# A change to a kernel

A Trainium2 kernel in Tile. Each change is traced through the code before it is run; then its result is given, and at the end why.

## The inputs

From the reference program:

~~~python
D_MODEL = 1024
BATCH = 1
SEQ = 256
DEPTH = 4
GRID_W = 64
CTX_LEN = 256
N_MIXERS = 4
N_GM = (DEPTH + 3) // 4
N_AT = (DEPTH + 2) // 4
N_HY = (DEPTH + 1) // 4
N_SSD = DEPTH // 4
NORM_EPS = 1e-6
FFN_HIDDEN = -(-8 * D_MODEL // (3 * 256)) * 256
GM_CHUNK = 128
GM_WIDTH = 2 * D_MODEL
GM_GROUPS = 8
AT_HEAD_DIM = 64
AT_Q_HEADS = D_MODEL // AT_HEAD_DIM
AT_KV_HEADS = 4
AT_Q_BLOCK = 128
ROPE_THETA = 10000.0
HY_ORDER = 2
HY_SHORT = 3
HY_BANDS = 16
HY_EMB = 1 + 2 * HY_BANDS
HY_FILT_W = 64
HY_FILT_OUT = 2 * (HY_ORDER - 1) * D_MODEL
HY_TARGET = 1e-2
HY_FAST_PCT = 0.3
HY_SLOW_PCT = 1.5
HY_MAX_DECAY = math.log(HY_TARGET) / HY_FAST_PCT
HY_MIN_DECAY = math.log(HY_TARGET) / HY_SLOW_PCT
SSD_INNER = 2 * D_MODEL
SSD_HEAD_DIM = 64
SSD_HEADS = SSD_INNER // SSD_HEAD_DIM
SSD_GROUPS = 4
SSD_STATE = 128
SSD_CONV = 3
SSD_CHUNK = 128
SSD_CONV_DIM = SSD_INNER + 2 * SSD_GROUPS * SSD_STATE
SSD_PROJ = SSD_INNER + SSD_CONV_DIM + 2 * SSD_HEADS
F32 = jnp.float32
~~~

The reference program's inputs, by name, type and shape:

~~~text
x: float32 [1, 256, 1024]
c: float32 [1, 1024]
ctx: float32 [1, 256, 1024]
c_ctx: float32 [1024]
norm1_g: float32 [4, 1024]
norm2_g: float32 [4, 1024]
mod_w: float32 [4, 1024, 6144]
mod_b: float32 [4, 6144]
ffn_w_in: float32 [4, 1024, 5632]
ffn_w_out: float32 [4, 2816, 1024]
final_g: float32 [1024]
gm_w_in: float32 [1, 1024, 4096]
gm_ln_g: float32 [1, 2048]
gm_ln_b: float32 [1, 2048]
gm_ws: float32 [1, 8, 128, 128]
gm_bs: float32 [1, 8, 128]
gm_w_out: float32 [1, 2048, 1024]
at_w_qkv: float32 [1, 1024, 1536]
at_q_g: float32 [1, 64]
at_k_g: float32 [1, 64]
at_w_out: float32 [1, 1024, 1024]
hy_w_in: float32 [1, 1024, 3072]
hy_conv_w: float32 [1, 3, 3072]
hy_conv_b: float32 [1, 3072]
hy_filt_w1: float32 [1, 33, 64]
hy_filt_b1: float32 [1, 64]
hy_filt_w2: float32 [1, 64, 64]
hy_filt_b2: float32 [1, 64]
hy_filt_w3: float32 [1, 64, 2048]
hy_filt_freq: float32 [1, 64]
hy_skip: float32 [1, 1024]
hy_w_out: float32 [1, 1024, 1024]
ssd_w_in: float32 [1, 1024, 5184]
ssd_conv_w: float32 [1, 3, 3072]
ssd_conv_b: float32 [1, 3072]
ssd_a_log: float32 [1, 2, 32]
ssd_dt_bias: float32 [1, 2, 32]
ssd_d_skip: float32 [1, 32]
ssd_norm_g: float32 [1, 2048]
ssd_w_out: float32 [1, 2048, 1024]
~~~

## The kernel

This version passes the check below. Parts that the changes do not touch are left out, as marked.

~~~python
import math
import numpy as np
import concourse.bass as bass
import concourse.tile as tile
from concourse import mybir
F32 = mybir.dt.float32
BF16 = mybir.dt.bfloat16
F32R = mybir.dt.float32r
I32 = mybir.dt.int32
AF = mybir.ActivationFunctionType
ALU = mybir.AluOpType
AX = mybir.AxisListType
P = 128
D = 1024
KT = D // P
SEQ = 256
CTX = 256
T = SEQ + CTX
DEPTH = 4
EPS = 1e-6
FFN = 2816
FT = FFN // P
GW = 2048
HEADS, KVH, HD = 16, 4, 64
SI = 2048
SG, SN, SH = 4, 128, 32
AHEAD = 100
LAG = 3
class Trunk:
    def __init__(self, tc, I, stack):
        self.tc, self.nc, self.I = tc, tc.nc, I
        nc = self.nc
        E = stack.enter_context
        self.cp = E(tc.tile_pool(name="consts", bufs=1))
        self.xp = E(tc.tile_pool(name="xres", bufs=1))
        self.wp = E(tc.tile_pool(name="wring", bufs=3))
        self.mp_guard = tc.tile_pool(name="modw", bufs=3, side="right")
        self.mp = self.mp_guard.__enter__()
        self.hp = E(tc.tile_pool(name="hmod", bufs=1))
        self.tp = E(tc.tile_pool(name="tmp", bufs=2))
        self.dp = E(tc.tile_pool(name="dram", bufs=1, space=bass.MemoryType.DRAM))
        self.spec = self.dp.tile([2, P, 2, 2, 512], F32, name="spec")
        self.pm = E(tc.tile_pool(name="pmm", bufs=8, space=bass.MemoryType.PSUM))
        self.modT, self.G = {}, {}
        self.soon, self.R, self.H, self.rest = [], None, None, None
        self.fill(iter(()), 0.0)
    def tmp(self, cols=T, dt=F32, tag="t", bufs=4):
        return self.tp.tile([P, cols], dt, tag=tag, bufs=bufs, name=tag)
    def psum(self):
        return self.pm.tile([P, 512], F32, tag="mm", name="mm")
    def load(self, name, shape, pool=None, tag=None):
        t = (pool or self.cp).tile(list(shape), F32, tag=tag or name, name=name)
        (self.nc.gpsimd if pool else self.nc.sync).dma_start(t, self.I[name])
        return t
    def setup(self):
        nc = self.nc
        cs = self.load("cT", [P, KT, 2])
        self.ident = self.load("ident", [P, P])
        self.ones = self.cp.tile([P, P], F32, tag="ones", name="ones")
        nc.vector.memset(self.ones, 1.0)
        self.cst = self.cp.tile([P, KT, 32], F32, tag="cst", name="cst")
        nc.vector.memset(self.cst, 0.0)
        nc.scalar.activation(self.cst[:, :, 0:2], cs, AF.Silu)
    def setup_x(self):
        self.x = []
        for k in range(KT):
            t = self.xp.tile([P, T], F32, tag=f"x{k}", name=f"x{k}")
            self.nc.sync.dma_start(t, self.I["xT"][k])
            self.x.append(t)
        self.modb = self.load("modb", [P, DEPTH, 48, 2])
        self.ng = self.load("ng", [P, DEPTH, 2, KT, 2])
        self.fg = self.load("fg", [P, KT])
    def setup_c(self):
        nc = self.nc
        self.cbc = self.mp.tile([P, 2, D], F32, tag="cbc", name="cbc", bufs=1)
        for v in range(2):
            for h in range(2):
                ps = self.psum()
                for j in range(4):
                    nc.tensor.matmul(ps[:, j * P:(j + 1) * P],
                                     self.cst[:, 4 * h + j, v:v + 1].to_broadcast([P, P]), self.ident,
                                     start=True, stop=True)
                nc.scalar.copy(self.cbc[:, v, h * 512:(h + 1) * 512], ps)
    def mod_tiles(self, i):
        if i not in self.modT:
            self.modT[i] = self.cp.tile([P, 48, 2], F32, tag="modT", name="modT", bufs=2)
            self.G[i] = self.cp.tile([P, 2, KT, 2], F32, tag="modG", name="modG", bufs=2)
        return self.modT[i], self.G[i]
    def mod_gain(self, i, n):
        m, g = self.mod_tiles(i)
        v = 32 if n else 8
        self.nc.vector.scalar_tensor_tensor(g[:, n], m[:, v:v + 8, :], 1.0, self.ng[:, i, n], ALU.add, ALU.mult)
    def mod_weights(self, pool):
        self.wm = {}
        for kt in range(KT):
            for h in range(2):
                src = self.I["modw0"][kt, h]
                if kt < 4:
                    w = pool.tile([P, 1024], F32, tag="wm0", name="wm0", bufs=8)
                    self.nc.sync.dma_start(w, src)
                    w = [w[:, :512], w[:, 512:]]
                else:
                    w = [self.hp.tile([P, 512], F32, tag=f"h{e}{2 * (kt - 4) + h}", name="wm0") for e in "hl"]
                    for j in range(2):
                        self.nc.sync.dma_start(w[j], src[:, j * 512:(j + 1) * 512])
                self.wm[kt, h] = w
                yield
    def mod_first(self):
        nc = self.nc
        m, g = self.mod_tiles(0)
        ps = self.psum()
        for kt in range(KT):
            for h in range(2):
                for jj in range(2):
                    j = 2 * h + jj
                    nc.tensor.matmul(ps[32 * j:32 * j + 32, :], self.cst[:, kt, :], self.wm[kt, h][jj],
                                     start=(kt == 0), stop=(kt == KT - 1))
                yield
        s = self.tmp(tag="sq", bufs=3)
        nc.scalar.copy(s, ps)
        pt = self.psum()
# ... lines 122 to 125 left out
            pt.rearrange("p (b j v) -> p j b v", b=4, j=4)[:, :, :, 0:2],
            self.modb[:, 0, 0:16, :].rearrange("p (j b) v -> p j b v", j=4), ALU.add)
        self.mod_gain(0, 0)
    def start(self, pool):
        self.setup()
        self.setup_c()
        filters, weights, first = self.filters(pool), self.mod_weights(pool), self.mod_first()
        run = lambda gen, n: [next(gen, None) for _ in range(n)]
        run(filters, 1)
        run(weights, 2)
        run(filters, 2)
        run(weights, 3)
        self.setup_x()
        run(weights, 11)
        run(first, 5)
        for n in range(5, 16):
            run(first, 1)
            if n == 15:
                r = self.rstd_rows(self.x, T, D, pool=False)
            if n > 7:
                run(filters, 1)
        with self.tc.high_priority(AHEAD):
            run(first, 1)
            self.R = self.rstd_cast(r, T)
        self.H = self.normed(0, 0)
        run(filters, 20)
    def mod(self, i, feats=range(48)):
        nc = self.nc
        m, g = self.mod_tiles(i)
        for f in feats:
            w = self.mp.tile([P, D], F32, tag="wmod", name="wmod", bufs=2)
            nc.sync.dma_start(w, self.I["modwT"][i, f])
            for v in range(2):
                u = self.mp.tile([P, D], BF16, tag="modu", name="modu", bufs=1)
                nc.vector.scalar_tensor_tensor(u, w, 1.0, self.cbc[:, v], ALU.mult, ALU.mult, accum_out=m[:, f, v:v + 1])
                if v == 1 and f % 8 == 7:
                    s = slice(f - 7, f + 1)
                    nc.vector.tensor_tensor(m[:, s], m[:, s], self.modb[:, i, s], ALU.add)
                    if f in (15, 39):
                        self.mod_gain(i, f // 32)
                yield
    def fill(self, steps, rate):
        self.filler, self.rate, self.credit = steps, rate, 0.0
    def fill_rest(self):
        for _ in self.filler:
            pass
    def mod_done(self):
        self.mp_guard.__exit__(None, None, None)
    def vec(self, i, v):
        return self.modT[i][:, v * 8:(v + 1) * 8, :]
    def rsqrt(self, m):
        nc = self.nc
        n = m.shape[-1]
        y = self.tp.tile([P, 2, 32], F32, tag="rs", name="rs", bufs=4)
        t, q = y[:, 0, :n], y[:, 1, :n]
        nc.vector.tensor_scalar(t.bitcast(I32), m.bitcast(I32), 1, None, ALU.logical_shift_right)
        nc.vector.tensor_scalar(t.bitcast(I32), t.bitcast(I32), -1, 0x5F3759DF, ALU.mult, ALU.add)
        for _ in range(3):
            nc.vector.tensor_tensor(q, t, t, ALU.mult)
            nc.vector.scalar_tensor_tensor(q, m, -0.5, q, ALU.mult, ALU.mult)
            nc.vector.scalar_tensor_tensor(t, q, 1.5, t, ALU.add, ALU.mult)
        return t
    def rstd_rows(self, tiles, n, count, pool=True):
        nc = self.nc
        for k, t in enumerate(tiles):
            sq = self.tmp(tag="sq", bufs=3)[:, :n]
            nc.scalar.activation(sq, t, AF.Square)
            left = len(tiles) - 1 - k
            if k == 0:
                acc = sq
            elif left:
                new = self.tmp(tag="sqa", bufs=1)[:, :n] if k == 1 else acc
                (nc.gpsimd if pool and left > 1 else nc.vector).tensor_tensor(new, acc, sq, ALU.add)
                acc = new
        return self.rstd_sums(acc, sq, count)
    def rstd_sums(self, acc, sq, count):
        nc = self.nc
        ps = self.psum()
        nt = sq.shape[-1] // P
        m = self.tp.tile([P, 2, 4], F32, tag="ms", name="ms", bufs=2)[:, :, :nt]
        for c, src in ((0, acc), (4, sq)):
            for t in range(nt):
                nc.tensor.matmul(ps[:, c + t:c + t + 1], src[:, t * P:(t + 1) * P], self.ones[:, 0:1], start=True, stop=True)
            if c == 0:
                nc.vector.tensor_scalar(m[:, 0], ps[:, :nt], 1.0 / count, EPS, ALU.mult, ALU.add)
# ... lines 211 to 213 left out
    def rstd_cast(self, r, n):
        R = []
        for t in range(n // P):
            if t % 2 == 0:
                R.append(self.psum()[:, :256])
            self.nc.tensor.matmul(R[-1][:, t % 2 * P:(t % 2 + 1) * P], r[:, t:t + 1].to_broadcast([P, P]), self.ident,
                                  start=True, stop=True)
        return R
    def rstd(self, tiles, n, count):
        return self.rstd_cast(self.rstd_rows(tiles, n, count), n)
    def normed(self, i, which, c0=0, c1=T):
        if self.H:
            H, self.H = self.H, None
            return H
        R, self.R = self.R or self.rstd([x[:, c0:c1] for x in self.x], c1 - c0, D), None
        H = self.hmod()
        for k in range(KT):
            for s in range(c0 // 256, c1 // 256):
                self.modulate(i, which, H[k], k, s, R[s - c0 // 256])
        return H
    def hmod(self):
        return [[self.hp.tile([P, T], F32R, tag=f"h{e}{k}", name=f"h{e}{k}") for e in "hl"] for k in range(KT)]
    def modulate(self, i, which, h, k, s, r):
        nc = self.nc
        c = slice(s * 256, s * 256 + 256)
        b, g = self.vec(i, 3 * which)[:, k, s:s + 1], self.G[i][:, which, k, s:s + 1]
        x, hi, lo = [a[:, c] for a in (self.x[k], *h)]
        t = self.tmp(tag="t")[:, :256]
        if k % 2 == 0:
            nc.vector.scalar_tensor_tensor(t, x, g, r, ALU.mult, ALU.mult)
            nc.scalar.activation(hi, t, AF.Identity, bias=b)
            nc.vector.scalar_tensor_tensor(lo, t, b, hi.bitcast(F32), ALU.add, ALU.subtract)
        else:
            nc.vector.tensor_tensor(t, x, r, ALU.mult)
            nc.scalar.activation(hi, t, AF.Identity, bias=b, scale=g)
            nc.scalar.activation(t, t, AF.Identity, bias=b, scale=g)
            nc.gpsimd.tensor_tensor(lo, t, hi.bitcast(F32), ALU.subtract)
    def split(self, hi, lo, src):
        self.nc.scalar.copy(hi, src)
        return self.nc.vector.tensor_tensor(lo, src, hi.bitcast(F32), ALU.subtract)
    def wpiece(self, aps, cols, into=None):
        nc = self.nc
        n = len(aps) * cols
        with self.tc.high_priority(AHEAD):
            raw = self.wp.tile([P, 1024], F32, tag="raw", name="raw")
            for j, ap in enumerate(aps):
                nc.sync.dma_start(raw[:, j * cols:(j + 1) * cols], ap)
            his, los = into or [[self.wp.tile([P, 1024], F32R, tag=t, name=t, bufs=2)] for t in ("whi", "wlo")]
            wd = his[0].shape[-1]
            for j in range(0, n, wd):
                e = min(n, j + wd)
                ins = self.split(his[j // wd][:, :e - j], los[j // wd][:, :e - j], raw[:, j:e])
        self.credit += self.rate
        with self.tc.issue_after(ins.ins):
# ... lines 268 to 271 left out
    def mm3(self, out, sh, sl, mh, ml, start, stop):
        nc = self.nc
        nc.tensor.matmul(out, sh, mh, start=start, stop=False)
        nc.tensor.matmul(out, sh, ml, start=False, stop=False)
        nc.tensor.matmul(out, sl, mh, start=False, stop=stop)
    def later(self, steps):
        self.soon.append(steps)
    def run_later(self, now=None):
        if now is None:
            now, self.soon = self.soon, []
        for g in now:
            if next(g, self) is not self:
                self.soon.append(g)
    def flush(self):
        while self.soon:
            self.run_later()
    def gemm(self, w, nk, groups, rhs, n, evac, mts=2, ps=None, ks=None, lead=False, first=False):
        ks = ks or range(nk)
        groups = list(groups)
        for gs in [groups[:2]] * lead + [[g] for g in groups[2 * lead:]]:
            kc = 1024 // (mts * P * len(gs))
            pg = ps or [self.psum() for _ in range(mts * len(gs))]
            for k0 in range(ks[0], ks[-1] + 1, kc):
# ... lines 295 to 297 left out
                R = [rhs(k0 + kk) for kk in range(kn)]
# ... lines 299 to 347 left out
        ps = [self.psum() for _ in range(4)]
# ... lines 349 to 362 left out
    def tail(self, i, v, w, nk, groups, halves, rhs, nxt, spare, H=None, mts=2):
# ... lines 364 to 366 left out
        def early(g, ps):
            res(g, ps)
            for k in range(g * mts, (g + 1) * mts):
                sq = self.tmp(tag="sq", bufs=3) if k else acc
                nc.scalar.activation(sq, self.x[k], AF.Square)
                if k:
                    nc.gpsimd.tensor_tensor(acc, acc, sq, ALU.add)
# ... lines 374 to 377 left out
        held, ps, sqs, R = {}, {}, {}, {}
        half = lambda s: slice(s * 256, s * 256 + 256)
        def load(j):
            g, k0 = pieces[j]
            cols = min(kc, nk - k0) * mts * P
            held[j] = self.wpiece([w[g][:, k0 * mts * P:k0 * mts * P + cols]], cols,
                                  spare[j // 2 % 2] if j % 2 else None)
# ... lines 385 to 400 left out
        def rstd(s):
            R[s] = self.rstd_sums(acc[:, half(s)], sqs[s], D)
        def cast(s):
            R[s] = self.rstd_cast(R[s], 256)[0]
        def modulate(s, ks):
            for k in ks:
                self.modulate(*nxt, H[k], k, s, R[s])
        def rest():
            rstd(1)
            yield
            cast(1)
            modulate(1, range(KT))
            yield
# ... lines 414 to 423 left out
        H = H or self.hmod()
# ... lines 425 to 428 left out
    def residual(self, i, v, c0, c1):
        nc = self.nc
        gate = self.vec(i, v)
        def evac(g, ps):
            for m in range(len(ps)):
                k = len(ps) * g + m
                for s in range(2):
                    a, b = max(c0, s * 256), min(c1, s * 256 + 256)
                    if a < b:
                        nc.vector.scalar_tensor_tensor(self.x[k][:, a:b], ps[m][:, a - c0:b - c0],
                                                       gate[:, k, s:s + 1], self.x[k][:, a:b], ALU.mult, ALU.add)
        return evac
    def gmlp(self, i):
        nc = self.nc
        GC, NG = 4, 8
        with self.tc.tile_pool(name="gmlp", bufs=1, reuse_waits="tile") as gp:
# ... lines 445 to 448 left out
            bs = gp.tile([P, NG, P], F32, tag="bs", name="bs")
            nc.gpsimd.dma_start(bs, self.I["gm_bs"].partition_broadcast(P))
            H = self.normed(i, 0)
            V = [gp.tile([P, GW], F32, tag=f"v{t}", name=f"v{t}") for t in range(4)]
            st = [gp.tile([P, 4, 6], F32, tag=f"st{t}", name=f"st{t}") for t in range(4)]
            def evac_v(c, ps):
                for t in range(4):
                    s = V[t][:, c * 512:(c + 1) * 512]
                    nc.scalar.activation(s, ps[t], AF.Gelu)
                    nc.vector.bn_stats(st[t][:, c, :], s)
                if c == 0:
                    self.fill(self.mod(i, range(16, 48)), 2.5)
            rs = gp.tile([P, NG, P], F32, tag="rs", name="rs")
            def row_sums():
                for j in range(2):
                    ps = self.psum()
                    nc.tensor.matmul(ps, self.ones, wsT[:, 4 * j:4 * j + 4, :].rearrange("p a b -> p (a b)"),
                                     start=True, stop=True)
                    nc.scalar.copy(rs[:, 4 * j:4 * j + 4, :].rearrange("p a b -> p (a b)"), ps)
                yield
            self.later(row_sums())
            self.gemm_tok(self.I["gm_wv"], KT, range(4), H, range(4), evac_v)
            for t in range(4):
                mv = gp.tile([P, 2], F32, tag="mv", name="mv", bufs=2)
# ... lines 473 to 478 left out
            Y = []
            U = {}
            def mix(c):
# ... lines 482 to 486 left out
                tb = gp.tile([P, P], F32, tag="tb", name="tb", bufs=2)
# ... lines 488 to 495 left out
            def evac_u(g, ps):
                for m in range(2):
                    c = 2 * g + m
                    U[c] = gp.tile([P, T], F32, tag=f"u{c}", name=f"u{c}")
                    nc.scalar.activation(U[c], ps[m], AF.Gelu)
                while len(Y) < min(2 * g, (0, 1, 3, 5, 8, 10, 12, 14)[g]):
                    mix(len(Y))
# ... lines 503 to 506 left out
            Z = [[self.hp.tile([P, T], F32R, tag=f"h{e}{k}", name=f"y{e}{k}") for e in "hl"] for k in range(8)]
            for j in range(2):
                quad = [gp.tile([P, 4, T], F32R, tag=f"v{2 * j + e}", name=f"z{j}{e}") for e in range(2)]
# ... lines 510 to 513 left out
            spare = [[[gp.tile([P, T], F32R, tag=f"u{4 * j + 2 * e + n}", name="spare") for n in range(2)]
                      for e in range(2)] for j in range(2)]
            self.tail(i, 2, self.I["gm_wo"], 16, [0], [1], lambda k: Z[k], (i, 1), spare, mts=4)
    def attn(self, i):
        nc = self.nc
        H = self.normed(i, 0)
        with self.tc.tile_pool(name="attn", bufs=1, reuse_waits="tile") as ap:
            A = lambda shape, tag, dt=F32, bufs=1: ap.tile(shape, dt, tag=tag, name=tag, bufs=bufs)
# ... lines 522 to 537 left out
            V = [[A([P, 2 * KVH + 1, HD], f"v{a}{t}", F32R) for a in "hl"] for t in range(4)]
# ... lines 539 to 542 left out
            def sums(m, ps, nh):
                sq = self.tmp(tag="sq", bufs=3)[:, :nh * HD]
                nc.scalar.activation(sq, ps, AF.Square)
                nc.vector.tensor_reduce(m, sq.rearrange("p (h d) -> p h d", h=nh), AX.X, ALU.add)
# ... lines 547 to 586 left out
            def rstd(m):
                nc.vector.tensor_scalar(m, m, 1.0 / HD, EPS, ALU.mult, ALU.add)
                return self.rsqrt(m.rearrange("p h t -> p (h t)")).rearrange("p (h t) -> p h t", t=4)
            def queries(c):
                m = A([P, 8, 4], "m4", bufs=2)
                held = []
                place = [[[self.mp.tile([P, D], F32R, tag="wmod", name="wq", bufs=2)] for _ in range(2)],
# ... lines 594 to 610 left out
            def turn_q(c, t, rot):
                cols = slice(t * P, (t + 1) * P)
                pt = self.psum()
                for j in range(4):
                    nc.tensor.transpose(pt[:, j * P:(j + 1) * P], rot[:, j * P:(j + 1) * P], self.ident)
                p4 = pt.rearrange("p (h t) -> p h t", h=4)
                for o in range(2):
                    u, w = slice(64 * o, 64 * o + 64), slice(64 - 64 * o, 128 - 64 * o)
                    q = qT[2 * c + o][:, :, cols]
                    nc.scalar.copy(q[u], p4[u])
                    nc.vector.tensor_tensor(q[w], p4[u], q[u].bitcast(F32), ALU.subtract)
                yield
            def turn_k(kd):
                for t in range(4):
                    pt = self.psum()
                    cols = slice(t * P, (t + 1) * P)
                    for j in range(KVH):
                        nc.tensor.transpose(pt[:, j * P:(j + 1) * P], kd[t][:, j * P:(j + 1) * P], self.ident)
                    self.split(kT[0][:, :, cols], kT[1][:, :, cols], pt.rearrange("p (h t) -> p h t", h=KVH))
                yield
            O = []
            def scores(h):
# ... lines 633 to 638 left out
                for t in range(4):
# ... lines 640 to 643 left out
                    nc.tensor.matmul(p, qq, kl[:, :n], start=False, stop=True)
                    ps.append(p)
                nc.vector.tensor_reduce(m[:, 0, 0:2], pc.rearrange("p (t k) -> p t k", t=2), AX.X, ALU.max)
                for t in (2, 3):
# ... lines 648 to 650 left out
                raw = self.wp.tile([P, 1024], F32, tag="raw", name="raw")
                for t in range(4):
                    p = A([P, 256], "p256", bufs=6) if t < 2 else raw[:, (t - 2) * T:(t - 1) * T]
                    nc.scalar.activation(p, ps[t], AF.Exp, bias=m[:, 1, t:t + 1], scale=sc[:, t:t + 1],
                                         accum_out=m[:, 2, t:t + 1])
                    out.append(p)
                nc.vector.reciprocal(m[:, 3], m[:, 2])
                for t in range(4):
                    if t == 3:
                        nc.vector.tensor_scalar(out[t], out[t], m[:, 3, t:t + 1], None, ALU.mult)
                    else:
                        nc.gpsimd.tensor_tensor(out[t], out[t], m[:, 3, t:t + 1].to_broadcast(out[t].shape), ALU.mult)
                return out
            pieces = ((0, 0, 2, (0, 1)), (1, 0, 4, (2, 3)), (1, 2, 4, (2, 3)))
            def turn(p, piece, h, l):
                _, k0, _, ts = piece
                pt = self.psum()
                for j in range(4):
                    k = k0 + j // 2
                    nc.tensor.transpose(pt[:, j * P:(j + 1) * P], p[ts[j % 2]][:, k * P:(k + 1) * P], self.ident)
                self.split(h, l, pt)
                return h, l
            def values(h, ps, piece, xh, xl):
                s, k0, k1, _ = piece
                o = h % 2
                for k in (k0, k0 + 1):
                    w = 2 * (h // 4) + 1 - o
                    vh, vl = [v[:, w:w + 2].rearrange("p a d -> p (a d)") for v in V[k]]
                    c = slice((k - k0) * 256, (k - k0) * 256 + 256)
                    self.mm3(ps[s][:, :256], vh, vl, xh[:, c], xl[:, c], o == 0 and k == 0, o == 1 and k == k1 - 1)
            S, X = {}, {}
            queue = lambda n: A([P, 4, T], f"q{n}", F32R)
# ... lines 683 to 688 left out
            for h in range(2, HEADS + 3):
# ... lines 690 to 693 left out
                tn, vl = h - 2, h - 3
                if vl >= 0 and vl % 2 == 0:
                    ps = [self.psum(), self.psum()]
                if 0 <= tn < HEADS:
                    bufs = [(A([P, T], "pth", F32R, 2), A([P, T], "ptl", F32R, 2))]
                    hl = [self.wp.tile([P, 1024], F32R, tag=n, name=n, bufs=2) for n in ("whi", "wlo")]
                    bufs += [[x[:, n * T:(n + 1) * T] for x in hl] for n in range(2)]
                for n, piece in enumerate(pieces):
                    if vl >= 0:
                        values(vl, ps, piece, *X.pop((vl, n)))
                    if 0 <= tn < HEADS:
                        X[tn, n] = turn(S[tn], piece, *bufs[n])
                if vl > 0 and vl % 2 == 1:
                    j = vl // 2
                    O.append((self.hp.tile([P, T], F32R, tag=f"hh{j}", name=f"oh{j}"),
                              self.hp.tile([P, T], F32R, tag=f"hl{j}", name=f"ol{j}")))
                    for a in range(2):
                        c = slice(a * 256, a * 256 + 256)
                        self.split(O[j][0][:, c], O[j][1][:, c], ps[a][:, :256])
            self.tail(i, 2, self.I["at_wo"], KT, [0, 1], [2, 3], lambda k: O[k], (i, 1), spare(0))
    def dwconv(self, out, ps, w, b, streams):
        nc = self.nc
        nc.scalar.activation(out, ps, AF.Identity, bias=b, scale=w[:, 1:2])
        o = out.rearrange("p (s t) -> p s t", s=streams)
        x = ps.rearrange("p (s t) -> p s t", s=streams)
        nc.vector.scalar_tensor_tensor(o[:, :, 1:], x[:, :, :255], w[:, 0:1], o[:, :, 1:], ALU.mult, ALU.add)
        nc.vector.scalar_tensor_tensor(o[:, :, :255], x[:, :, 1:], w[:, 2:3], o[:, :, :255], ALU.mult, ALU.add)
    def sine(self, out, ps, bias, freq, pool):
        nc = self.nc
        a = pool.tile([64, SEQ], F32, tag="sa", name="sa")
        k = pool.tile([64, SEQ], F32, tag="sk", name="sk")
        nc.vector.tensor_scalar(a, ps, bias, freq, ALU.add, ALU.mult)
        nc.vector.tensor_scalar(k, a, 1.0 / (2.0 * math.pi), 12582912.0, ALU.mult, ALU.add)
        nc.vector.tensor_scalar(k, k, -12582912.0, None, ALU.add)
        nc.vector.scalar_tensor_tensor(a, k, -6.28125, a, ALU.mult, ALU.add)
        nc.vector.scalar_tensor_tensor(a, k, -(2.0 * math.pi - 6.28125), a, ALU.mult, ALU.add)
        nc.vector.tensor_scalar(a, a, 3.1415925, -3.1415925, ALU.min, ALU.max)
        nc.scalar.activation(out, a, AF.Sin)
    def tables(self, pool, name, tag):
        raw = self.wp.tile([P, 1024], F32, tag="raw", name="raw")[:, :512]
        self.nc.sync.dma_start(raw, self.I[name])
        hl = [pool.tile([P, 512], F32R, tag=f"{tag}{e}", name=f"{tag}{e}") for e in "hl"]
        self.split(hl[0], hl[1], raw)
        return [a.rearrange("p (a b c) -> p a b c", a=2, b=2) for a in hl]
    def dft(self, F, c, src):
        out = []
        for p in range(2):
            ps = self.psum()
            self.mm3(ps, F[0][:, p, c], F[1][:, p, c], src[p][0], src[p][1], True, True)
            out.append(ps)
        return out
    def filters(self, pf):
        nc, I = self.nc, self.I
        ft = pf.tile([33, SEQ], F32, tag="ft", name="ft")
        w1 = pf.tile([33, 64], F32, tag="w1", name="w1")
        w2 = pf.tile([64, 64], F32, tag="w2", name="w2")
        w3 = pf.tile([64, 2 * D], F32, tag="w3", name="w3")
        fv = pf.tile([64, 3], F32, tag="fv", name="fv")
        tm = pf.tile([P, 2], F32, tag="tm", name="tm")
        sk = pf.tile([1, D], F32, tag="sk_", name="sk_")
        dl = self.wp.tile([P, D], F32, tag="raw", name="raw")
        dec = pf.tile([P, 2, D], F32, tag="dec", name="dec")
        for t, n in ((ft, "hy_ft"), (w1, "hy_w1"), (w2, "hy_w2"), (fv, "hy_fv"), (tm, "hy_tm"), (sk, "hy_sk")):
            nc.sync.dma_start(t, I[n])
        nc.gpsimd.dma_start(dl, I["hy_dl"].partition_broadcast(P))
        h1 = pf.tile([64, SEQ], F32, tag="h1", name="h1")
        h2 = pf.tile([64, SEQ], F32, tag="h2", name="h2")
        ps = self.psum()
        nc.tensor.matmul(ps[:64, :SEQ], w1, ft, start=True, stop=True)
        self.sine(h1, ps[:64, :SEQ], fv[:, 0:1], fv[:, 2:3], pf)
        yield
        nc.sync.dma_start(w3, I["hy_w3"])
        ps = self.psum()
        nc.tensor.matmul(ps[:64, :SEQ], w2, h1, start=True, stop=True)
        self.sine(h2, ps[:64, :SEQ], fv[:, 1:2], fv[:, 2:3], pf)
        yield
        for tt in range(2):
            nc.scalar.activation(dec[:, tt], dl, AF.Exp, scale=tm[:, tt:tt + 1])
        F = self.tables(pf, "hy_F", "F")
        yield
        for c in range(2):
            cc = slice(c * 512, c * 512 + 512)
            taps = []
            for tt in range(2):
                kk = []
                for d in range(2):
                    ps = self.psum()
                    nc.tensor.matmul(ps, h2[:, tt * P:(tt + 1) * P], w3[:, d * D + c * 512:d * D + c * 512 + 512],
                                     start=True, stop=True)
                    k = pf.tile([P, 512], F32, tag=f"k{d}", name=f"k{d}")
                    nc.vector.tensor_tensor(k, ps, dec[:, tt, cc], ALU.mult)
                    if tt == 0 and d == 0:
                        nc.vector.tensor_tensor(k[0:1, :], k[0:1, :], sk[:, cc], ALU.add)
                    if tt == 0 and d == 1:
                        nc.gpsimd.memset(k[0:1, :], 0.0)
                    kk.append(k)
                two = []
                for n, op in enumerate((ALU.add, ALU.subtract)):
                    ks = self.tmp(tag="t")
                    nc.gpsimd.tensor_tensor(ks, kk[0], kk[1], op)
                    hl = [pf.tile([P, 512], F32R, tag=f"ks{n}{tt}{e}", name=f"ks{n}{tt}{e}") for e in "hl"]
                    self.split(hl[0], hl[1], ks)
                    two.append(hl)
                taps.append(two)
                yield
            for n in range(2):
                e, o = self.dft(F, n, [taps[0][n], taps[1][n]])
                odd = self.tmp(tag="t")
                nc.scalar.copy(odd, o)
                for f, op in enumerate((ALU.add, ALU.subtract)):
                    k = pf.tile([P, 512], F32, tag="ko", name="ko", bufs=2)
                    nc.vector.tensor_tensor(k, e, odd, op)
                    nc.scalar.dma_start(self.spec[c, :, n, f], k)
                yield
    def hyena(self, i):
        nc = self.nc
        I = self.I
        H = self.normed(i, 0)
        with self.tc.tile_pool(name="hyena", bufs=1, reuse_waits="tile") as pa:
            B = lambda tag, dt=F32, bufs=1: pa.tile([P, T], dt, tag=tag, name=tag, bufs=bufs)
            cw = self.load("hy_cw", [P, 24, 3], pool=pa)
            cb = self.load("hy_cb", [P, 24], pool=pa)
            F = self.tables(pa, "hy_F", "F")
            G = self.tables(pa, "hy_G", "G")
            U, X0 = {}, {}
            rhs = lambda k: H[k]
            spareK = lambda: [[pa.tile([P, 2, 2, 1, 256], F32R, tag="K", name="K", bufs=2)
                               .rearrange("p a b c d -> p (a b c d)")] for e in range(2)]
            spare = [spareK(), [[B(f"y{2 * e + n}", F32R) for n in range(2)] for e in range(2)]]
            def evac_u(g, ps):
                c = self.tmp(tag="t")
                U[g] = B("u", bufs=6)
                self.dwconv(c, ps[0], cw[:, 8 + g], cb[:, 8 + g:9 + g], 2)
                self.dwconv(U[g], ps[1], cw[:, 16 + g], cb[:, 16 + g:17 + g], 2)
                nc.gpsimd.tensor_tensor(U[g], U[g], c, ALU.mult)
                if g % 2 == 1:
                    self.later(conv(g // 2))
            def conv(q):
                Kc = pa.tile([P, 2, 2, 1, 256], F32, tag="K", name="K", bufs=2)
                nc.sync.dma_start(Kc[:, :, :, 0], self.spec[q // 2][:, :, :, q % 2 * 256:q % 2 * 256 + 256])
                blocks = [(s, j) for s in range(2) for j in range(2)]
                both = lambda ap: ap.rearrange("p (s c) -> p s c", s=2)
                gain = lambda c, f: Kc[:, c, f].to_broadcast([P, 2, 256])
                uT = []
                for p in range(2):
                    pt = self.psum()
                    for n, (s, j) in enumerate(blocks):
                        u = U[2 * q + j][:, s * 256:s * 256 + 256].rearrange("p (t a) -> p a t", a=2)
                        nc.tensor.transpose(pt[:, n * P:(n + 1) * P], u[:, p], self.ident)
                    hl = B(f"uh{p}", F32R), B(f"ul{p}", F32R)
                    self.split(hl[0], hl[1], pt)
                    uT.append(hl)
                yield
                X = {}
                for c in range(2):
                    e, o = self.dft(F, c, uT)
                    odd = self.tmp(tag="t")
                    nc.scalar.copy(odd, o)
                    for f, op in enumerate((ALU.add, ALU.subtract)):
                        X[c, f] = B(f"x{c}{f}")
                        nc.vector.tensor_tensor(X[c, f], e, odd, op)
                Y2 = {}
                for c in range(2):
                    for f in range(2):
                        a, b = [B(f"u{e}{f}") if c else self.tmp(tag="t") for e in "hl"]
                        nc.vector.tensor_tensor(both(a), both(X[0, f]), gain(c, f), ALU.mult)
                        nc.vector.tensor_tensor(both(b), both(X[1, f]), gain(1 - c, f), ALU.mult)
                        nc.gpsimd.tensor_tensor(a, a, b, ALU.add if c else ALU.subtract)
                        Y2[c, f] = a
                yield
                Z = {}
                for c in range(2):
                    for p, op in enumerate((ALU.add, ALU.subtract)):
                        z = B(f"x{c}{p}")
                        nc.vector.tensor_tensor(z, Y2[c, 0], Y2[c, 1], op)
                        Z[c, p] = B(f"zh{2 * c + p}", F32R), B(f"zl{2 * c + p}", F32R)
                        self.split(*Z[c, p], z)
                yield
                yt = []
                for p in range(2):
                    ps = self.psum()
                    for c in range(2):
                        self.mm3(ps, G[0][:, c, p], G[1][:, c, p], *Z[c, p], c == 0, c == 1)
                    yt.append(B(f"yt{p}"))
                    nc.scalar.copy(yt[p], ps)
                yield
                for n, (s, j) in enumerate(blocks):
                    if n % 2 == 0:
                        pair = self.psum()
# ... lines 883 to 887 left out
            def evac_0(g, ps):
                for m in range(2):
                    k = 2 * g + m
                    X0[k] = B("x0", bufs=4) if k > 3 else self.tmp(tag="t")
                    self.dwconv(X0[k], ps[m], cw[:, k], cb[:, k:k + 1], 2)
                    if k < 4:
                        nc.gpsimd.tensor_tensor(Y[k], Y[k], X0[k], ALU.mult)
            self.lead(I["hy_wu"], range(2), H, evac_u, spare)
            Y = [B(f"y{k}") for k in range(KT)]
            self.gemm(I["hy_wu"], KT, range(2, 8), rhs, T, evac_u, first=True)
            self.gemm(I["hy_w0"], KT, range(4), rhs, T, evac_0, first=True)
            self.flush()
            Z = []
            for k in range(KT):
                hl = (self.hp.tile([P, T], F32R, tag=f"hh{k}", name=f"zh{k}"),
                      self.hp.tile([P, T], F32R, tag=f"hl{k}", name=f"zl{k}"))
                if k > 3:
                    nc.vector.tensor_tensor(Y[k], Y[k], X0[k], ALU.mult)
                self.split(hl[0], hl[1], Y[k])
                Z.append(hl)
            spare = [spareK(), [[B(t, F32R) for t in ("Fh", "Fl")], [B(t, F32R) for t in ("Gh", "Gl")]]]
            self.tail(i, 2, I["hy_wo"], KT, [0, 1], [2, 3], lambda k: Z[k], (i, 1), spare)
# ... lines 910 to 924 left out
    def ssd(self, i):
        nc, I, tc = self.nc, self.I, self.tc
        NX = SI // P
        H = self.normed(i, 0)
        full = lambda k: H[k]
        lat = lambda k: (H[k][0][:, CTX:], H[k][1][:, CTX:])
        with tc.tile_pool(name="ssd", bufs=1, reuse_waits="tile") as sp, \
                tc.tile_pool(name="ssdD", bufs=1, space=bass.MemoryType.DRAM) as dp:
            A = lambda shape, tag, bufs=1, dt=F32: sp.tile(shape, dt, tag=tag, name=tag, bufs=bufs)
            cw = self.load("ssd_cw", [P, 24, 3], pool=sp)
            cb = self.load("ssd_cb", [P, 24], pool=sp)
            dsk = self.load("ssd_dsk", [P, NX], pool=sp)
            ngm = self.load("ssd_ng", [P, NX], pool=sp)
            tri = [self.load(n, [P, P], pool=sp) for n in ("triF", "triR")]
# ... lines 939 to 947 left out
            rows = dp.tile([64, SEQ], F32, name="rows")
            def evac_dt(g, ps):
                d = A([P, T], "yo0")[:64]
                nc.scalar.copy(d, ps[0][:64])
                self.later(steps(d))
# ... lines 953 to 989 left out
            BF = [A([P, T], f"bf{g}") for g in range(SG)]
            BT = [A([P, SG * SN], f"bt{t}") for t in range(4)]
            CF = [A([P, SEQ], f"cf{g}") for g in range(SG)]
            def conv_silu(out, ps, j, streams):
                c = self.tmp(tag="t")[:, :256 * streams]
                self.dwconv(c, ps, cw[:, j], cb[:, j:j + 1], streams)
                nc.scalar.activation(out, c, AF.Silu)
            def turn_b():
                for t in range(4):
                    pt = self.psum()
                    for j in range(SG):
                        nc.tensor.transpose(pt[:, j * P:(j + 1) * P], BF[j][:, t * P:(t + 1) * P], self.ident)
                    nc.scalar.copy(BT[t], pt)
                yield
            def evac_b(g, ps):
                for m in range(2):
                    conv_silu(BF[2 * g + m], ps[m], 16 + 2 * g + m, 2)
                if g == 1:
                    self.later(turn_b())
            def evac_c(g, ps):
                for m in range(2):
                    conv_silu(CF[2 * g + m], ps[m], 20 + 2 * g + m, 1)
            XF, ZF, YN, M = {}, {}, {}, {}
            def evac_x(g, ps):
                for m in range(2):
                    j = 2 * g + m
                    XF[j] = A([P, SEQ], "xf", bufs=8)
                    xc = A([P, SEQ], "xc", bufs=2)
                    c = self.tmp(tag="t")
                    self.dwconv(c, ps[m], cw[:, j], cb[:, j:j + 1], 2)
                    nc.scalar.activation(xc, c[:, :CTX], AF.Silu)
                    nc.scalar.activation(XF[j], c[:, CTX:], AF.Silu)
                    self.later(turn_x(j, xc))
                if g == 1:
                    self.later(weights(0))
            def turn_x(j, xc):
                pt = self.psum()
                for t in range(4):
                    nc.tensor.transpose(pt[:, t * P:(t + 1) * P], (xc, XF[j])[t // 2][:, (t % 2) * P:(t % 2 + 1) * P],
                                        self.ident)
                nc.scalar.copy(XT[j // 4][:, :, (j % 4) * P:(j % 4 + 1) * P], pt.rearrange("p (t c) -> p t c", t=4))
                yield
            def evac_z(g, ps):
                for m in range(2):
                    ZF[2 * g + m] = A([P, SEQ], "zf", bufs=5)
                    nc.scalar.activation(ZF[2 * g + m], ps[m], AF.Silu)
                if g % 2 == 0:
                    self.later(scan(g // 2))
            def per_head(ap, n):
                return ap.rearrange("p (h d) -> p h d", d=1).to_broadcast([P, 8, n])
            def heads(ap):
                return ap.rearrange("p (h d) -> p h d", h=8)
# ... lines 1042 to 1073 left out
            def scan(g):
                hs = hsl(g)
                xt = [XT[g][:, t] for t in range(4)]
                def state(ps, d, ts):
                    for n, t in enumerate(ts):
                        xw = A([P, 512], "xw", bufs=2)
                        nc.gpsimd.tensor_tensor(heads(xw), heads(xt[t]), per_head(wst[:, t, hs[d]], HD), ALU.mult)
                        nc.tensor.matmul(ps, BT[t][:, g * SN:(g + 1) * SN], xw, start=(n == 0), stop=(n == len(ts) - 1))
# ... lines 1082 to 1130 left out
                R = self.rstd_cast(r, SEQ)
# ... lines 1132 to 1138 left out
            XT = [A([P, 4, 512], "xt", bufs=2) for _ in range(SG)]
# ... lines 1140 to 1144 left out
            Y = {}
            def split_y(q):
                hi, lo = [self.hp.tile([P, 2, SEQ], F32R, tag=f"h{s}{q // 2}", name=f"y{s}{q // 2}")
                          for s in "hl"] if q % 2 == 0 else Y[q - 1][2:]
                self.split(hi[:, q % 2], lo[:, q % 2], YN[q])
                Y[q] = (hi[:, q % 2], lo[:, q % 2], hi, lo)
# ... lines 1151 to 1161 left out
    def final(self, out):
        nc = self.nc
        R = self.rstd([x[:, CTX:] for x in self.x], SEQ, D)
        for k in range(KT):
            y = self.tmp(tag="t")[:, :SEQ]
            nc.vector.scalar_tensor_tensor(y, self.x[k][:, CTX:], self.fg[:, k:k + 1], R[0], ALU.mult, ALU.mult)
            nc.sync.dma_start(out[k], y)
    def ffn(self, i, c0=0, c1=T):
        nc = self.nc
        n = c1 - c0
        H = self.normed(i, 1, c0, c1)
        with self.tc.tile_pool(name=f"ffn{i}", bufs=1, reuse_waits="tile") as ap:
            A = []
            def evac(g, ps):
                sg = self.tmp(tag="t")[:, :n]
                nc.scalar.activation(sg, ps[0], AF.Silu)
                nc.vector.tensor_tensor(sg, ps[1], sg, ALU.mult)
                if g == 1 and i < DEPTH - 1:
                    self.fill(self.mod(i + 1), 96 / 56)
                hl = both(g)
                self.split(hl[:, 0], hl[:, 1], sg)
                A.append((hl[:, 0], hl[:, 1]))
            both = lambda g: ap.tile([P, 2, n], F32R, tag=f"a{g}", name=f"a{g}")
# ... lines 1185 to 1192 left out
            H = self.hmod()
            spare = [[[h[e][:, 256:] for h in H[4 * j:4 * j + 4]] for e in range(2)] for j in range(2)]
            self.tail(i, 5, w2, FT, range(3), [3], lambda k: A[k], (i + 1, 0), spare, H)
def feat_layout(w, cols):
    k = w.shape[0] // P
    out = []
    for c in cols:
        out.append(w[:, c].reshape(k, P, len(c)).transpose(1, 0, 2).reshape(P, -1))
    return np.ascontiguousarray(np.stack(out))
def rope_tables():
    f = np.float32
    t = np.arange(SEQ)
    inv = f(10000.0) ** (-np.arange(16, dtype=f) / f(16))
    ang = np.concatenate([(t // 64).astype(f)[:, None] * inv, (t % 64).astype(f)[:, None] * inv], -1)
    cs = np.stack([np.cos(ang), np.sin(ang)], 0).astype(f)
    return np.ascontiguousarray(cs.reshape(2, 2, P, 32).transpose(2, 0, 1, 3))
def hyena_tables():
# ... lines 1210 to 1213 left out
    F = fw.transpose(1, 0, 2, 3).reshape(P, 512).astype(f)
    G = (fw / 256.0).transpose(3, 2, 0, 1).reshape(P, 512).astype(f)
# ... lines 1216 to 1223 left out
def host(inp):
    g = lambda n: np.asarray(inp[n])
    A = {}
# ... lines 1227 to 1284 left out
def trunk(tc, I, stages):
    from contextlib import ExitStack
    with ExitStack() as stack:
        K = Trunk(tc, I, stack)
        stages(K)
def whole(K, out):
    with K.tc.tile_pool(name="start", bufs=1, reuse_waits="tile") as pool:
        K.start(pool)
    for i, mixer in enumerate((K.gmlp, K.attn, K.hyena, K.ssd)):
        if i == DEPTH - 1:
            K.mod_done()
        mixer(i)
        K.ffn(i, CTX if i == DEPTH - 1 else 0)
    K.final(out)
def kernel(**inputs):
# ... lines 1300 to 1303 left out
    I = {n: nc.dram_tensor(f"in_{n}", a.shape, mybir.dt.from_np(a.dtype), kind="ExternalInput").ap()
         for n, a in arrays.items()}
    out = nc.dram_tensor("out_0_dram", (KT, P, SEQ), F32, kind="ExternalOutput").ap()
# ... lines 1307 to 1312 left out
~~~

## The check

Each version is built for the chip and then run in the instruction-level simulator with its race detector on. The run must end, and the outputs must be finite and agree with the reference within bounds. A version can fail by a data race, a semaphore race, a deadlock, NaN or inf, wrong values, a read of memory that it has not written, or a refusal by the build. The simulator fills memory that was never written with NaN and refuses most reads of bytes that still belong to an earlier tile. Tile gives a tile its slot at its first write; tiles of one tag take their slots in the order in which the code first writes them, while other ready work may be reordered; a deadlock over slots is found when the kernel is built.

## Change 1, to the kernel above

~~~diff
--- before.py
+++ after.py
@@ -25,6 +25,7 @@
 SI = 2048
 SG, SN, SH = 4, 128, 32
 AHEAD = 100
+PLAN = (-4, 5, -2, 4, -1, 0, 1, -1)
 LAG = 3
 class Trunk:
     def __init__(self, tc, I, stack):
@@ -96,7 +97,8 @@
             for h in range(2):
                 src = self.I["modw0"][kt, h]
                 if kt < 4:
-                    w = pool.tile([P, 1024], F32, tag="wm0", name="wm0", bufs=8)
+                    place, tag = ((self.wp, "whi"), (self.wp, "wlo"), (self.mp, "wmod"), (pool, "wm0"))[kt]
+                    w = place.tile([P, 1024], F32, tag=tag, name="wm0", bufs=2)
                     self.nc.sync.dma_start(w, src)
                     w = [w[:, :512], w[:, 512:]]
                 else:
@@ -138,12 +140,13 @@
         self.setup_x()
         run(weights, 11)
         run(first, 5)
-        for n in range(5, 16):
-            run(first, 1)
-            if n == 15:
+        for n in PLAN:
+            if n == 0:
                 r = self.rstd_rows(self.x, T, D, pool=False)
-            if n > 7:
-                run(filters, 1)
+            elif n > 0:
+                run(first, n)
+            else:
+                run(filters, -n)
         with self.tc.high_priority(AHEAD):
             run(first, 1)
             self.R = self.rstd_cast(r, T)
@@ -771,40 +774,41 @@
             nc.scalar.activation(dec[:, tt], dl, AF.Exp, scale=tm[:, tt:tt + 1])
         F = self.tables(pf, "hy_F", "F")
         yield
+        taps, out = {}, []
+        for c, p in ((0, 0), (0, 1), (1, 0), (1, 1)):
+            cc = slice(c * 512, c * 512 + 512)
+            kk = []
+            for d in range(2):
+                ps = self.psum()
+                nc.tensor.matmul(ps, h2[:, p * P:(p + 1) * P], w3[:, d * D + c * 512:d * D + c * 512 + 512],
+                                 start=True, stop=True)
+                k = pf.tile([P, 512], F32, tag=f"k{d}", name=f"k{d}")
+                nc.vector.tensor_tensor(k, ps, dec[:, p, cc], ALU.mult)
+                if p == 0 and d == 0:
+                    nc.vector.tensor_tensor(k[0:1, :], k[0:1, :], sk[:, cc], ALU.add)
+                if p == 0 and d == 1:
+                    nc.gpsimd.memset(k[0:1, :], 0.0)
+                kk.append(k)
+            for n, op in enumerate((ALU.add, ALU.subtract)):
+                ks = self.tmp(tag="t")
+                nc.gpsimd.tensor_tensor(ks, kk[0], kk[1], op)
+                hl = [pf.tile([P, 512], F32R, tag=f"ks{c}{n}{p}{e}", name=f"ks{e}") for e in "hl"]
+                self.split(hl[0], hl[1], ks)
+                taps[c, n, p] = hl
+            yield
         for c in range(2):
-            cc = slice(c * 512, c * 512 + 512)
-            taps = []
-            for tt in range(2):
-                kk = []
-                for d in range(2):
-                    ps = self.psum()
-                    nc.tensor.matmul(ps, h2[:, tt * P:(tt + 1) * P], w3[:, d * D + c * 512:d * D + c * 512 + 512],
-                                     start=True, stop=True)
-                    k = pf.tile([P, 512], F32, tag=f"k{d}", name=f"k{d}")
-                    nc.vector.tensor_tensor(k, ps, dec[:, tt, cc], ALU.mult)
-                    if tt == 0 and d == 0:
-                        nc.vector.tensor_tensor(k[0:1, :], k[0:1, :], sk[:, cc], ALU.add)
-                    if tt == 0 and d == 1:
-                        nc.gpsimd.memset(k[0:1, :], 0.0)
-                    kk.append(k)
-                two = []
-                for n, op in enumerate((ALU.add, ALU.subtract)):
-                    ks = self.tmp(tag="t")
-                    nc.gpsimd.tensor_tensor(ks, kk[0], kk[1], op)
-                    hl = [pf.tile([P, 512], F32R, tag=f"ks{n}{tt}{e}", name=f"ks{n}{tt}{e}") for e in "hl"]
-                    self.split(hl[0], hl[1], ks)
-                    two.append(hl)
-                taps.append(two)
-                yield
             for n in range(2):
-                e, o = self.dft(F, n, [taps[0][n], taps[1][n]])
+                e, o = self.dft(F, n, [taps[c, n, p] for p in range(2)])
                 odd = self.tmp(tag="t")
                 nc.scalar.copy(odd, o)
                 for f, op in enumerate((ALU.add, ALU.subtract)):
-                    k = pf.tile([P, 512], F32, tag="ko", name="ko", bufs=2)
+                    k = pf.tile([P, 512], F32, tag="ko", name="ko", bufs=8)
                     nc.vector.tensor_tensor(k, e, odd, op)
-                    nc.scalar.dma_start(self.spec[c, :, n, f], k)
-                yield
+                    out.append((c, n, f, k))
+                yield
+        for c, n, f, k in out:
+            nc.scalar.dma_start(self.spec[c, :, n, f], k)
+        yield
     def hyena(self, i):
         nc = self.nc
         I = self.I
~~~

### Trace

1. The diff, hunk by hunk.
   - A module constant `PLAN = (-4, 5, -2, 4, -1, 0, 1, -1)` is added.
   - `mod_weights`: for kt < 4 the `wm0` tile, formerly eight slots in `pool`, goes by kt to `wp`/`whi`, `wp`/`wlo`, `mp`/`wmod` or `pool`/`wm0`, with bufs=2 each.
   - `start`: the loop `for n in range(5, 16)` becomes a walk over `PLAN`. Zero runs `rstd_rows`, a positive n advances `first`, a negative n advances `filters`.
   - `filters`: all four (c, p) tap groups now come before the transforms. Tags become `ks{c}{n}{p}{e}`, `ko` goes from 2 to 8 slots, and the stores to `self.spec` move to the end, after the last transform.

2. The new homes of the weights. Each kt < 4 makes two tiles, h = 0 and 1, so each tag needs two slots and has two. `whi` and `wlo` are elsewhere `[P, 1024]` F32R with bufs=2, and `wmod` is `[P, D]` with bufs=2. An F32 tile of 1024 columns is 4 KiB per partition in every case, so no slot grows. Does anything else claim these tags before the matmuls of `mod_first` release them? Within `start`, `tables` and `dl` use `raw` only, `cbc` has its own tag, and `wmod` is next written by `mod`, which is filled in from `gmlp`. No slot cycle is visible here.

3. Space in the start pool. `wm0` falls from 8 to 2 tiles of 4 KiB, a saving of 24 KiB. The `ks` tiles go from 8 to 16 of 2 KiB, adding 16 KiB. `ko` goes from 2 to 8 of 2 KiB, adding 12 KiB. The net growth is 4 KiB per partition; the total cannot be formed, because the input tables and several pools are partly left out. Nothing is concluded from it.

4. Advances of `filters`. Yields in the new body: three up to `tables`, four for tap groups, four for transforms, one after the stores, so 12. Before the plan 1 + 2 = 3 are taken. The plan takes 4 + 2 + 1 + 1 = 8, reaching 11, which is the end of the last transform. `run(filters, 20)` then issues the eight stores and ends the generator. All of `self.spec` is written: c, n and f each run over 2, eight blocks.

5. Can the eight `ko` tiles block, now that no store runs until the end? The tiles made are 2 × 2 × 2 = 8 and the slots are 8, so none waits on another's store. The `t` tag has four slots; each `ks` is finished with after its `split` and each `odd` after its two adds, so those slots turn over without reference to the stores.

6. Are the transforms reading the right taps? `self.dft(F, n, [taps[c, n, p] for p in range(2)])` takes pairs (hi, lo) for p = 0 and 1, as `taps[0][n]`, `taps[1][n]` did. Each combination has its own tag, so c = 1 does not overwrite c = 0 while it waits. The skip row is still added at p == 0, d == 0, and row 0 of the other is still cleared. The values agree.

7. Advances of `weights`: 2 + 3 + 11 = 16, and `mod_weights` yields once per (kt, h), 8 × 2 = 16. All of `self.wm` exists before `run(first, 5)`.

8. Advances of `first`. In `mod_first` the `yield` stands in the h loop, after the two matmuls of jj: 8 × 2 = 16 yields. The first `next` issues kt 0, h 0; the fifth issues kt 2, h 0; the sixteenth issues kt 7, h 1 with `stop=True` and stops at that yield. What follows it, `nc.scalar.copy(s, ps)`, the transpose work, the add of `self.modb[:, 0, 0:16, :]` and `self.mod_gain(0, 0)`, needs a seventeenth `next`.
   - Before the change: 5, then 11 trips of `run(first, 1)` for n = 5 to 15, then 1 under `high_priority`: 17. The tail ran there. That count also shows that the unprinted lines 122 to 125 cannot hold a yield that left `mod_gain` out.
   - After: 5, then from the plan 5 + 4 + 1 = 10, then 1: 16.

9. Does the 0 in `PLAN` count as an advance? No: its branch is `r = self.rstd_rows(...)` alone, whereas the old trip n == 15 did both `run(first, 1)` and `rstd_rows`. The entries that reach `run(first, n)` are 5, 4 and 1. So the last `run(first, 1)`, under high priority, issues the matmuls of kt 7, h 1 rather than the tail.

10. Is `first` resumed anywhere else? It is a local of `start`; after that block come only `self.normed(0, 0)` and `run(filters, 20)`. Dropping a suspended generator does not run its remaining statements. The PSUM tile `ps` holds a finished sum that nobody reads.

11. Who then writes what `normed(0, 0)` reads? `self.R` is set, so `modulate(0, 0, ...)` runs for every k and s. It reads `b = self.vec(0, 0)[:, k, s:s + 1]`, which is `modT[0]` features 0 to 7, and `g = self.G[0][:, 0, k, s:s + 1]`. The other writer of `modT[0]` is `self.fill(self.mod(i, range(16, 48)), 2.5)` in `gmlp`: features 16 to 47 only. Its `mod_gain` fires at f = 39 and writes `G[0][:, 1]`. So features 0 to 15 and `G[0][:, 0]` are written by nothing, and both tiles are read before any write at all has given them a slot.

12. The first consumer is k = 0: `scalar_tensor_tensor(t, x, g, r, ...)` with g unwritten, then the activation with `bias=b` unwritten. This holds on every schedule, since no write exists to be ordered before the reads. If it went on, the NaN fill would spread through H to the output.

13. `rstd_rows` moved ahead of two `first` steps. It reads `self.x`, loaded by `setup_x` earlier, and takes its own PSUM tile; no dependence on `first` is lost.

14. Weighing: the storage moves and the filter reordering close, with the space total unformed. The certain fault is the missing seventeenth advance of `mod_first`, which leaves the first layer's shift and gain unwritten before `modulate` reads them. The forecast is a read of memory that was never written, met ahead of the NaN that would follow from it.

Verdict before the run: it reads memory that it has not written, or goes out of bounds (chance of passing: 3 in 100).

### Result

The version read memory that it had not written, or went out of bounds.

~~~text
RuntimeError: Attempt to read data for sbuf tensor modG_236 (id: 65) accessed memory that's uninitialized
~~~

## Trying a fix

Step 8 names the fault and step 11 its readers: `modG_236` (id 65) is a tile of tag `modG`, here `G[0]`, left unwritten because `first` gets 16 advances. `PLAN` must supply 11 of the 17 instead of 10, so 4 becomes 5.

~~~diff
--- before.py
+++ after.py
@@ -26,5 +26,5 @@
 SG, SN, SH = 4, 128, 32
 AHEAD = 100
-PLAN = (-4, 5, -2, 4, -1, 0, 1, -1)
+PLAN = (-4, 5, -2, 5, -1, 0, 1, -1)
 LAG = 3
 class Trunk:
~~~

The counts become 5 + 11 + 1 = 17, so the high-priority advance issues the copy, the bias add and `mod_gain(0, 0)` before `normed(0, 0)` reads them. The counts of `filters` and `weights` stay, and no tile grows. The new risk is slot order: the tail takes another `sq` tile and another PSUM tile among the reordered filter work. The tail did so before the change too, after `rstd_rows`, so this weighs little. Chance of passing: 92 in 100.

The patched version passed the check.

The run confirms that an eleventh advance from `PLAN` suffices, and that the moved weights, the eight `ko` slots and the late stores pass with it; the patched version was not run on a chip. It cures the fault by issuing the missing writes and gives up no part of the change. Raising 1 to 2 would make the same count, but no run tried it.

## Why change 1 failed

The rule that decides the case is that memory never written may not be read as an input of a Vector instruction, here the gain `g` of `scalar_tensor_tensor`; it comes from the stated check. A generator's lines after its last `yield` run only if it is resumed once more.

Before the change the loop `for n in range(5, 16)` advanced `first` on each of its 11 trips, the one that ran `rstd_rows` included, so the tail was reached.

On a chip (not run) the same reads would take whatever bytes lay in SBUF as gain and shift, so results would be wrong: the missing writes are a fault of the code, not only of the checker.

The trace in hindsight. The forecast was right, and by the real cause. Steps 8, 9 and 11 decided it, and they hold.

The other recounts agree: 12 yields in `filters`, 11 taken before the last run, 16 in `mod_weights`, 8 `ko` tiles in 8 slots, and a net 4 KiB of growth in the start pool.

The patched version, which differs in one number, settles the doubt left in step 3 about space: the same pools fit. Step 8 leans on the passing kernel for the lines of `mod_first` left out, not on a guess. The runs showed no second fault.

To carry over. When a schedule of generator advances is rewritten as a table, add up the advances each generator gets before its results are read. Compare them with its yields, plus one where code follows the last `yield`, since that code runs only on the extra advance. `mod_weights` has no such code, so its 16 advances for 16 yields are enough.
